# A change to a kernel

A Trainium2 kernel in Tile. Each change is traced through the code before it is run; then its result is given, and at the end why.

## The inputs

From the reference program:

~~~python
D_MODEL = 1024
BATCH = 1
SEQ = 256
DEPTH = 2
HGRN_WIDTH = D_MODEL // 2
HGRN_HEAD_DIM = 128
HGRN_HEADS = HGRN_WIDTH // HGRN_HEAD_DIM
HGRN_CHUNK = 64
HGRN_PROJ = 4 * HGRN_WIDTH
RWKV_WIDTH = D_MODEL // 2
RWKV_HEAD_DIM = 64
RWKV_HEADS = RWKV_WIDTH // RWKV_HEAD_DIM
RWKV_DECAY_LORA = 64
RWKV_AAA_LORA = 64
RWKV_GATE_LORA = 128
RWKV_LN_EPS = 64e-5
RWKV_PROJ = 3 * RWKV_WIDTH + RWKV_DECAY_LORA + RWKV_AAA_LORA + RWKV_GATE_LORA
AR_PROJ = HGRN_PROJ + RWKV_PROJ
ATTN_HEADS = 8
ATTN_HEAD_DIM = D_MODEL // ATTN_HEADS
MOBA_BLOCK = 256
MOBA_TOPK = 3
MOBA_QCHUNK = 64
ROPE_THETA = 10000.0
D_FF = 4 * D_MODEL
PLE_DIM = 256
N_EVEN = (DEPTH + 1) // 2
N_ODD = DEPTH // 2
NORM_EPS = 1e-6
DEPTH_2 = 1
CHUNK = 64
D_MIX = D_MODEL
C_CONV = D_MIX // 4
CONV_WIDTH = 31
N_HEADS = 8
HEAD_DIM = 64
D_ATT = N_HEADS * HEAD_DIM
D_Q_LAT = 256
D_KV_LAT = 128
IDX_HEADS = 8
IDX_DIM = 64
TOPK_MAX = 256
Q_BLOCK = 128
C_POOL = D_MIX // 4
POOL_WINDOWS = (2, 4, 8, 16)
N_GROUPS = 4
def setup_inputs(seed=0):
    out = dict(first_inputs(seed))
    for name, value in second_inputs(seed + 1).items():
        if name != "x":
            out[name + "_2"] = value
    return out
def setup_inputs(seed=0):
    import zlib
    import numpy as np
    out = dict(_drawn_inputs(seed))
    spreads = {}
    factors = {'hgrn_lb': 3.672,
     'hgrn_onorm': 2.802,
     'rwkv_w2': 8.0,
     'rwkv_a2': 3.958,
     'rwkv_kk': 8.0,
     'rwkv_ka': 2.883,
     'rwkv_ln_w': 3.048,
     'rwkv_ln_b': 6.899,
     'q_norm': 8.0,
     'k_norm': 8.0,
     'norm1_g_2': 8.0,
     'conv_b_2': 8.0,
     'conv_ln_g_2': 8.0,
     'conv_ln_b_2': 8.0,
     'q_norm_g_2': 8.0,
     'kv_norm_g_2': 8.0,
     'w_uq_2': 3.973,
     'w_uk_2': 3.839,
     'pool_scale_2': 7.923,
     'norm2_g_2': 6.173,
     'router_g_b_2': 8.0,
     'router_e_b_2': 8.0}
    for name, (base, spread) in spreads.items():
        noise = np.random.default_rng([zlib.crc32(name.encode()), seed]).standard_normal(out[name].shape)
        drawn = base * np.exp(spread * noise) if base else spread * noise
        out[name] = jnp.asarray(drawn.astype(out[name].dtype))
    for name, factor in factors.items():
        out[name] = (out[name] * factor).astype(out[name].dtype)
    return out
~~~

## The kernel

This version passes the check below. Parts that the changes do not touch are left out, as marked.

~~~python
from contextlib import ExitStack, nullcontext
import numpy as np
import concourse.bass as bass
import concourse.tile as tile
# ... lines 5 to 11 stand in the diff
AF = mybir.ActivationFunctionType
ALU = mybir.AluOpType
AX = mybir.AxisListType
PSUM = bass.MemoryType.PSUM
S = 256
D = 1024
KT = 8
# ... lines 19 to 23 left out
KORD = [2, 3, 4, 5, 6, 7, 0, 1]
PLACE = dict(al=0, bd00=1, bd01=2, bd10=3, bd11=4, rh=5, rx=6, vx=7, vt=8, bkt=9, Ekr0=10, Ekr1=11, Ebr0=12, Ebr1=13,
             bon=14, gt=15, hE=16, n1=17, bc=18, hq=1, hv=2, hg=3, xn0=10, xn1=11, lora=12, Lc=13, eL=14, kp=15, yy0=12, yy1=13, oo=1,
# ... lines 27 to 40 left out
def tile_body(ctx, tc, a, out, stop=None, dbg=None):
    nc = tc.nc
    V, A, G, T = nc.vector, nc.scalar, nc.gpsimd, nc.tensor
# ... lines 44 to 50 stand in the diff
    w0 = ctx.enter_context(tc.tile_pool(name="w0", bufs=1))
    pa = ctx.enter_context(tc.tile_pool(name="pa", bufs=4, space=PSUM))
    ppool = []
    def psa():
        return pa.tile([128, 512], F32, name="acc")
# ... lines 56 to 60 left out
        if dbg is not None and name in dbg:
# ... lines 62 to 64 left out
    for tb in range(2):
# ... lines 66 to 77 left out
    def col(name, i=0, n=1):
        o, _ = COLS[name]
        return cols[:, o + i:o + i + n]
    def row_bcast(pool, name, src, n, eng=None, tag=None):
        t = pool.tile([128, n], F32, name=name, tag=tag or name)
        (eng or nc.scalar).dma_start(t, src.partition_broadcast(128))
        return t
    def slab(src, k, n, parts=1):
        t = wpool[-1].tile([128, k, n], F32, name="w", tag=wturn[0], padded_shape=[128, 2048 // n, n])
        wturn.append(wturn.pop(0))
        m = n // parts
# ... lines 89 to 124 stand in the diff
        G.tensor_tensor(outap, outap, mhalf[:, :n], ALU.pow)
    def token_rstd(name, src=None):
        ss = w0.tile([128, 2, 2], F32, name="ss", bufs=2)
        src = x if src is None else src
        rs = keep.tile([128, 2], F32, name=name)
        def part(h):
            for tb in range(2):
                junk = w0.tile([128, 512], BF16, name="junk", bufs=1)
# ... lines 133 to 138 left out
    def full_rstd(name, src=None):
# ... lines 140 to 144 left out
        for k0 in range(0, len(kts), 2):
# ... lines 146 to 153 left out
    def scaled(i, dst, src, s):
        if i % 2:
            A.activation(dst, src, AF.Copy, scale=s)
        else:
            V.tensor_scalar(dst, src, s, None, op0=mult)
    def plain(i, dst, src):
        if i % 2:
            A.copy(dst, src)
# ... lines 162 to 171 stand in the diff
                part(h)
        return xT, half, finish
# ... lines 174 to 184 stand in the diff
        else:
            order = [(h, k0) for h in range(ncol // 512) for k0 in range(0, nkt, 4)]
        for h, k0 in order:
            if first:
                acc = accs[h]
# ... lines 190 to 200 stand in the diff
                    mid()
            if k0 == order[-1][1]:
                for tb in range(2):
                    consume(tb, h, acc[tb])
# ... lines 205 to 209 left out
    def out2(yT):
        acc = [[psa() for tb in range(2)] for h in range(2)]
        def rows(w, h, ks, tbs=range(2)):
# ... lines 213 to 235 stand in the diff
        yield
    cond = keep.tile([128, 8], F32, name="cond")
    mc = keep.tile([128, 3, 4, 4], F32, name="mc")
    mcf = mc.rearrange("p g (s h) i -> p (g s) (h i)", s=2)
    def modulation():
        for g in range(3):
            acc = mp[-1].tile([128, 2048], F32, name="macc")
            for k in range(KT):
                w = wm.tile([128, 2048], F32, name="wm", tag="w")
                with tc.issue_after(last[0].ins):
                    nc.sync.dma_start(w, a["mod_w"][k * 128:(k + 1) * 128, g * 2048:(g + 1) * 2048])
                for q in range(4):
                    ac, wq = acc[:, q * 512:(q + 1) * 512], w[:, q * 512:(q + 1) * 512]
# ... lines 249 to 266 left out
    def mixer0():
        es = ctx.enter_context(ExitStack())
        R = es.enter_context(tc.tile_pool(name="R0", bufs=1))
        RW = es.enter_context(tc.tile_pool(name="R0w", bufs=2))
# ... lines 271 to 279 left out
        def t2(shape, name):
            return RW.tile(shape, F32, name=name, tag="t2", bufs=5)
        dg = R.tile([128, 2, 128], F32, name="dg")
        ss = R.tile([128, 4], F32, name="ss0")
        for tb in range(2):
            junk = wsp[-1].tile([128, D], BF16, name="sq0", tag="s")
            A.activation(junk, x[:, tb, :], AF.Square, accum_out=ss[:, tb:tb + 1])
# ... lines 287 to 293 stand in the diff
        for k0 in range(0, KT, 2):
            p = psb()
            for tb in range(2):
                for i in range(2):
# ... lines 298 to 304 stand in the diff
        omu = R.tile([128, 14], F32, name="omu")
        V.tensor_scalar(omu, col("mu", 0, 14), -1.0, 1.0, op0=mult, op1=add)
        hw0 = R.tile([128, 8], F32, name="hw0")
        V.tensor_scalar(hw0, col("w0", 0, 8), 0.5, None, op0=mult)
        ka2 = R.tile([128, 8], F32, name="ka2")
        V.tensor_scalar(ka2[:, 0:4], col("k_a", 0, 4), 0.5, None, op0=mult)
        V.tensor_scalar(ka2[:, 4:8], col("k_a", 0, 4), -0.5, 1.0, op0=mult, op1=add)
# ... lines 312 to 315 left out
        V.tensor_reduce(lt[:, :, 0:1], lb3, AX.X, amax)
        V.tensor_tensor(lt[:, :, 1:4], lb3, lt[:, :, 0:1].to_broadcast([128, 4, 3]), sub)
# ... lines 318 to 322 left out
        def tick(n=1):
# ... lines 324 to 335 stand in the diff
            e = RW.tile([128, S + 1], F32, name="ext")
# ... lines 337 to 348 stand in the diff
        A.activation(gd, gd, AF.Tanh, scale=0.5)
        V.tensor_scalar(gd, gd, 0.5, 0.5, op0=mult, op1=add)
        la = w0.tile([128, 2, 4, S], F32, name="la", tag="aTh")
        kkx = w0.tile([128, 2, 4, S], F32, name="kkx", tag="aTl")
        ld, ta, kx, kk = la[:, 0], la[:, 1], kkx[:, 0], kkx[:, 1]
        for s, dst in ((0, ld), (1, ta)):
            for j2 in range(2):
                p = psb()
                for i in range(2):
                    j = 2 * j2 + i
                    T.matmul(p[:, i * 256:(i + 1) * 256], lora[:, s, j * 128:(j + 1) * 128], wa, start=True, stop=True)
                    A.activation(dst[:, j, :], p[:, i * 256:(i + 1) * 256], AF.Tanh, scale=0.5,
                                 bias=hw0[:, s * 4 + j:s * 4 + j + 1])
# ... lines 362 to 379 left out
        for j in range(4):
# ... lines 381 to 390 stand in the diff
        L4 = Lc.rearrange("p j (b s t) -> p (j b) s t", b=2, s=2)
        tot = R.tile([128, 8, 2], F32, name="tot")
        V.tensor_copy(tot, L4[:, :, :, 63])
        V.tensor_tensor(L4[:, :, 0, :], L4[:, :, 0, :], tot[:, :, 0:1].to_broadcast([128, 8, 64]), sub)
        V.tensor_tensor(ld, Lc, ld, sub)
# ... lines 396 to 398 left out
        A.activation(Lc, Lc, AF.Exp, scale=-1.0)
# ... lines 400 to 403 left out
        for j2 in range(2):
# ... lines 405 to 420 left out
        V.tensor_scalar(ta, ta, 0.5, 0.5, op0=mult, op1=add)
# ... lines 422 to 425 left out
        for m in range(2):
            for h in range(2):
# ... lines 428 to 431 left out
                V.tensor_tensor(t[s], (ta, kp)[m][s], Lc[s], mult)
# ... lines 433 to 439 stand in the diff
            G.memset(t, 0.0)
# ... lines 441 to 449 left out
        for b in range(2):
            bs = slice(b * 128, b * 128 + 128)
# ... lines 452 to 491 left out
        bon = r4([128, 4, S], "bon")
# ... lines 493 to 562 left out
        def levels():
# ... lines 564 to 585 left out
            for l in range(5, 7):
                for b in range(2):
                    for hh in range(2):
                        g = first(l, b, hh)
                        if last:
                            then(*last)
# ... lines 592 to 598 stand in the diff
        def chain():
            SAs = [t2([128, 512], f"SA{b}") for b in range(2)]
            def inner(b):
                ps = psb()
                for h in range(8):
                    hs = slice(h * 64, h * 64 + 64)
                    T.matmul(ps[:, hs], Tu[:, 8 * b + h, :], X[b][:, hs], start=True, stop=True)
                A.copy(SAs[b], ps)
# ... lines 607 to 614 left out
            for h in range(2):
                hs = slice(h * 64, h * 64 + 64)
# ... lines 617 to 626 left out
            for b in range(2):
# ... lines 628 to 649 left out
                ys.append(y)
                yield
            for b in range(2):
                bs = slice(b * 128, b * 128 + 128)
                p = psb()
                for j in range(4):
# ... lines 656 to 669 stand in the diff
            A.activation(hE[:, j, :], hE[:, j, :], AF.Ln, bias=1.0, scale=lt[:, j, 6:7])
        V.tensor_tensor(n1, hE, n1, sub)
        A.activation(hE, n1, AF.Exp)
        V.tensor_scalar(hE, hE, -0.5, 0.5, op0=mult, op1=add)
# ... lines 674 to 677 left out
        for j2 in range(2):
            def useq(i, p):
# ... lines 680 to 689 stand in the diff
        G.memset(ST, 0.0)
        for l in range(9):
            if l == 0:
                for b in range(2):
                    bs = slice(b * 128, b * 128 + 128)
                    p = psa()
                    for h in range(4):
                        T.matmul(p[:, h * 128:(h + 1) * 128], hE[:, h, bs], q[:, h, bs], start=True, stop=True)
# ... lines 698 to 744 left out
        for b in range(2):
            p = psa()
            for h in range(4):
                hs = slice(h * 128, h * 128 + 128)
# ... lines 749 to 758 left out
        hg = h4([128, 4, S], "hg")
        for j2 in range(2):
            def useg(i, p):
                j = 2 * j2 + i
                th = RW.tile([128, S], F32, name="th")
# ... lines 764 to 780 stand in the diff
        xT, half, finish = xf
# ... lines 782 to 785 left out
        acc = [[psa() for h in range(2)] for tb in range(2)]
# ... lines 787 to 822 stand in the diff
                xs = x[:, tb, h * 512:(h + 1) * 512]
                V.scalar_tensor_tensor(xs, acc[tb][h], rs2[:, tb:tb + 1], xs, op0=mult, op1=add)
        up(0)
        rows = None
        for j in range(32):
# ... lines 828 to 831 left out
            if j == 8:
                rows = ple_rows(l)
# ... lines 834 to 837 left out
        es.close()
        return rows
# ... lines 840 to 848 stand in the diff
        ss = work.tile([128, 2, 2], F32, name="pss")
# ... lines 850 to 861 stand in the diff
        G.tensor_tensor(rh, ss[:, :, 0], ss[:, :, 1], add)
        rsqrt_small(rh, rh, 1.0 / D, EPS)
        G.tensor_scalar(rh, rh, 0.5, None, op0=mult)
        for tb in range(2):
            A.activation(pg[:, tb, :], pg[:, tb, :], AF.Copy, scale=rh[:, tb:tb + 1])
        return pg, rh
    def ple(l, rows, xf, mid):
        pg, rh = rows
        xT, half, _ = xf
        half(1)
        def gate(tb, h, p):
            th = work.tile([128, 512], F32, name="th")
# ... lines 874 to 878 left out
    def attention(oT, xf):
        es = ctx.enter_context(ExitStack())
        R = es.enter_context(tc.tile_pool(name="R1", bufs=1, reuse_waits="tile"))
        RW = es.enter_context(tc.tile_pool(name="R1w", bufs=3, reuse_waits="tile"))
# ... lines 883 to 896 left out
        xT, half, finish = xf
# ... lines 898 to 961 left out
        def probs_turned(h):
            e = state[h]
            p = psb()
            for i, o in enumerate((0, 2, 1)):
                T.transpose(p[:, i * 128:(i + 1) * 128], e[:, o * 128:(o + 1) * 128], ident)
            eT = state[h] = RW.tile([128, 384], F32, name="eT", bufs=8)
            A.copy(eT, p[:, 0:384])
        def values(h):
            hs, eT = slice(h * 128, h * 128 + 128), state[h]
# ... lines 971 to 977 stand in the diff
                for f, h in plan.get(n[0], ()):
# ... lines 979 to 1004 left out
    def second(R, mcf, yT, raw, turned, last_square, ss2, consts):
        es = ctx.enter_context(ExitStack())
        R2 = es.enter_context(tc.tile_pool(name="R2", bufs=1))
        RW = es.enter_context(tc.tile_pool(name="R2w", bufs=2))
        RD = es.enter_context(tc.tile_pool(name="R2d", bufs=3))
        RL = es.enter_context(tc.tile_pool(name="R2l", bufs=1))
        def t2(name, slot):
            return R2.tile([128, 2, 16 + S], F32, name=name, tag=f"t{slot}")
# ... lines 1013 to 1033 left out
        gate1 = R.tile([128, D], F32, name="gate1", tag="gate1")
        raw[:] = turned(0)
        spread(gate1, lambda i: mcf[:, 2, i:i + 1], psa)
        raw[:] += turned(4)
        rsB = t2("rsB", 0)[:, 0, 0:S]
        p = psa()[:, 0:256]
        for tb in range(2):
            last_square(tb)
# ... lines 1042 to 1065 stand in the diff
        proj(1024, lambda i, p: A.copy(av[:, i, :], p))
        def useg(i, p):
            th = RW.tile([128, S], F32, name="cgt")
            A.activation(th, p, AF.Tanh, scale=0.5)
            V.scalar_tensor_tensor(u[:, i, 30:], th, 1.0, av[:, i, :], op0=add, op1=mult)
        proj(1280, useg)
        kib = t2("kib", 1)[:, :, 0:S]
        with tc.issue_after(after.ins):
# ... lines 1074 to 1100 left out
        for tb in range(2):
# ... lines 1102 to 1109 left out
        for tb in range(2):
            T.transpose(p[:, tb * 128:(tb + 1) * 128], ck[:, tb * 128:(tb + 1) * 128], ident)
        ks = R2.tile([128, 4], F32, name="ks")
        for tb in range(2):
# ... lines 1114 to 1116 left out
        for tb in range(2):
# ... lines 1118 to 1121 left out
        for tb in range(2):
# ... lines 1123 to 1156 left out
        for tb in range(2):
            for i in range(2):
                T.matmul(p[:, tb:tb + 1], csq[:, i, tb * 128:(tb + 1) * 128], ones[:, 0:1], start=(i == 0), stop=(i == 1))
        A.copy(rq, p[:, 0:2])
        rsqrt_small(rq, rq, 1.0 / 256, EPS)
        G.tensor_scalar(rq, rq, 0.125, None, op0=mult)
        qT = R2.tile([128, 4, S], F32, name="qT", tag="q")
        for j in range(4):
            p = psb()[:, 0:256]
            mm_feat(p, w_uq, cg, 2, j * 128)
            A.copy(qT[:, j, :], p)
# ... lines 1168 to 1174 stand in the diff
            for b in range(2):
                nk = 128 * (b + 1)
                o = 0 if b == 0 else 128
                p = psa()
                p2 = p[:, 0:2 * nk].rearrange("p (h k) -> p h k", h=2)
                T.matmul(p2, qT[:, j, b * 128:(b + 1) * 128], kbd[j][:, :, 0:nk], start=True, stop=True)
                st = RW.tile([128, 8], F32, name="dst", bufs=4)
                eb = e[:, :, o:o + nk]
# ... lines 1183 to 1195 left out
        def context(j, e):
            po = psb()
            for i in range(2):
                p = psb()
                for n, o in enumerate((0, 1, 2)):
                    T.transpose(p[:, n * 128:(n + 1) * 128], e[:, i, o * 128:(o + 1) * 128], ident)
                eT = RW.tile([128, 384], F32, name="deT")
                plain(i, eT, p[:, 0:384])
                h = 2 * j + i
                ps = po[i * 64:(i + 1) * 64, :]
# ... lines 1206 to 1212 stand in the diff
            G.memset(s2[:, :, 0:16], 0.0)
# ... lines 1214 to 1221 left out
            G.tensor_tensor(pm, pm, pe[:, :, 16:], sub)
        def pooled():
# ... lines 1224 to 1230 stand in the diff
            cv = tcv("cv")
            cv2 = tcv("cv2")[:, 0, :]
            for w in range(31):
                order = tc.issue_after(chosen.ins) if w >= W0 else nullcontext()
                with order:
# ... lines 1236 to 1265 left out
            for tb in range(2):
                V.tensor_scalar(ct[:, tb, :], p[:, tb * 256:(tb + 1) * 256], mv[:, tb, 0:1], mv[:, tb, 2:3], op0=sub, op1=mult)
# ... lines 1268 to 1272 left out
            for i in range(2):
                yh = RW.tile([128, S], F32, name="yh", tag="hf", bufs=4)
# ... lines 1275 to 1282 stand in the diff
        for j in range(4):
            e2 = soft(j + 1) if j < 3 else None
            if j == 2:
                last_product = out2(yT)
            after = context(j, e)
# ... lines 1288 to 1309 left out
        return es, lambda mid: last_product.send((mixres, mid)), rwg
    ahead, loads = [], []
    def fetch(slot, src, n=512):
        t = slot[0].tile([128, 4, 512], F32, name="ew", tag=slot[1])[:, :, 0:n]
# ... lines 1314 to 1320 stand in the diff
            k = i // 8 * 4 + i % 4
            ahead.append(fetch(slot, w[0:4, k * 128:(k + 1) * 128, :]))
# ... lines 1323 to 1347 left out
    def moe(consts, mcf, plg, rstd):
        es = ctx.enter_context(ExitStack())
        R3 = es.enter_context(tc.tile_pool(name="R3", bufs=1))
        RW = es.enter_context(tc.tile_pool(name="R3w", bufs=2))
# ... lines 1352 to 1356 left out
        for tb in range(2):
# ... lines 1358 to 1386 left out
        V.scalar_tensor_tensor(el, oh[0], BIG, el, op0=mult, op1=add)
# ... lines 1388 to 1390 left out
        for dst, e in pairs:
# ... lines 1392 to 1400 left out
        acc = [[psa() for h in range(2)] for tb in range(2)]
# ... lines 1402 to 1405 left out
        slot = R3.tile([128, 2, 2], F32, name="slot")
# ... lines 1407 to 1423 left out
        V.scalar_tensor_tensor(slot4, fl, 992.0, rsel, op0=mult, op1=add)
# ... lines 1425 to 1433 left out
        V.tensor_reduce(cmax[:, 0:1], p[:, 64:96], AX.X, amax)
        def count_rounds():
            V.tensor_tensor(cmax[:, 1:8], cmax[:, 0:1].to_broadcast([128, 7]), thr, ALU.is_gt)
# ... lines 1437 to 1443 stand in the diff
            turn[0] += 1
            return ahead.pop(0) if ahead else fetch(slot, src, n)
        def group(sl, w1, w3, w2, acc, first, last, done=None, big=None):
            oo = RW.tile([128, 2, 128], F32, name="oo", bufs=1)
            og = RW.tile([128, 2, 128], F32, name="og", bufs=1)
            if big is None:
# ... lines 1450 to 1452 left out
            for tb, (c0, c1) in enumerate(cc):
                V.tensor_scalar(oo[:, tb, :], iota, c0, rs[:, tb:tb + 1], op0=ALU.is_equal, op1=mult)
# ... lines 1455 to 1490 left out
            for c, n in ((0, 512), (512, 256), (768, 256)) if done else ((0, 512), (512, 512)):
# ... lines 1492 to 1499 left out
                for tb in range(2):
                    T.matmul(acc[tb][c // 512][:, c % 512:c % 512 + n], ogT[:, tb * 128:(tb + 1) * 128], y,
# ... lines 1502 to 1505 left out
        fr = R3.tile([128, 2], F32, name="frs")
        xf, parts, ends = [], [0, 0], []
        def done(tb, c, n):
            if not xf:
                xf[:] = [wsp[-1].tile([128, D], F32, name="xf", tag="s") for i in range(2)]
            k = parts[tb]
            parts[tb] += 1
            part = acc[tb][c // 512][:, c % 512:c % 512 + n]
            junk = w0.tile([128, 512], BF16, name="junk", bufs=1)[:, 0:n]
            A.activation(junk, part, AF.Square, accum_out=ss[:, k, tb:tb + 1])
            if c + n < D:
                V.tensor_tensor(xf[tb][:, c:c + n], part, fg[:, c:c + n], mult)
                if k == 0:
                    V.tensor_scalar(ss[:, 3, tb:tb + 1], ss[:, 0, tb:tb + 1], 1.0 / D, EPS, op0=mult, op1=add)
                else:
                    V.scalar_tensor_tensor(ss[:, 3, tb:tb + 1], ss[:, k, tb:tb + 1], 1.0 / D, ss[:, 3, tb:tb + 1],
                                           op0=mult, op1=add)
            else:
# ... lines 1524 to 1527 left out
                e1 = A.activation(xf[tb][:, 512:D], xf[tb][:, 512:D], AF.Copy, scale=fr[:, tb:tb + 1])
                ends[:] = [e0, e1]
                for hs, eng in ((slice(0, 512), nc.sync), (slice(512, D), nc.scalar)):
                    eng.dma_start(out[tb * 128:(tb + 1) * 128, hs], xf[tb][:, hs])
        fg = None
        sg = R3.tile([128, 4], F32, name="sg")
        for g in range(8):
            if g:
                V.tensor_tensor(sg, slot4, gbase[:, 4 * g:4 * g + 4], sub)
            if g == 7:
                pool, tag = slots.pop()
                fg = pool.tile([128, 2 * D], F32, name="fg", tag=tag)[:, 0:D]
                spread(fg, lambda i: col("final_g", i))
            es4 = slice(4 * g, 4 * g + 4)
            group(sg if g else slot4, a["exp_w1"][es4], a["exp_w3"][es4], a["exp_w2"][es4], acc, False, g == 7,
                  done if g == 7 else None, None if g else scratch)
            if g == 0:
                count_rounds()
        pool, tag = slots.pop()
        sums = pool.tile([128, 2, D], F32, name="sums", tag=tag)
        for i in range(2):
            with tc.issue_after(ends[i].ins):
                for h in range(2):
                    plain(i, sums[:, i, h * 512:(h + 1) * 512], acc[i][h])
        rounds = nc.values_load(cint[0:1, 0:1], min_val=0, max_val=7)
        with tc.If(rounds > 0):
# ... lines 1554 to 1564 left out
            for tb in range(2):
                o = wsp[-1].tile([128, D], F32, name="o", tag="s")
                V.scalar_tensor_tensor(o, sums[:, tb, :], rs4[:, tb:tb + 1], fg, op0=mult, op1=mult)
# ... lines 1568 to 1574 stand in the diff
    e0.close()
    RM = ctx.enter_context(tc.tile_pool(name="RM", bufs=1, reuse_waits="tile"))
    wm = ctx.enter_context(tc.tile_pool(name="wm", bufs=6, reuse_waits="tile"))
    part = modulation()
    xf = x_to_features("xT", col("mlp_norm0", 0, 8), "rsf0")
    dense_tok(aT, KT, a["w_out_ar"], D, residual, mid=lambda: xf[1](0), first=True)
    dump("x1", x)
    xp = x_to_features("aT")
    e1 = ctx.enter_context(ExitStack())
    work = e1.enter_context(tc.tile_pool(name="work1", bufs=2, reuse_waits="tile"))
    rows = ffn(0, 2, xf, lambda: xp[1](0))
    dump("x2", x)
    xa = x_to_features("xT", col("attn_norm1", 0, 8), "rs1")
# ... lines 1588 to 1594 stand in the diff
    es.close()
    e1 = ctx.enter_context(ExitStack())
    work = e1.enter_context(tc.tile_pool(name="work2", bufs=2, reuse_waits="tile"))
    dump("x4", x)
    xq = x_to_features("aT")
    rows = ffn(1, 3, xg, lambda: xq[1](0))
# ... lines 1601 to 1610 left out
    def turned(k0):
        res = []
        for k in range(k0, k0 + 4, 2):
# ... lines 1614 to 1617 left out
            res += [p[:, 0:256], p[:, 256:512]]
        return res
    def both():
        for tb in range(2):
            mean_square(ss2, tb, 0, 512, 0)
    ple(1, rows, xq, both)
# ... lines 1624 to 1631 stand in the diff
    rs3 = keep.tile([128, 2], F32, name="rs3")
# ... lines 1633 to 1640 left out
    def turn(tb, k0, n, copy):
# ... lines 1642 to 1648 left out
        for tb in range(2):
# ... lines 1650 to 1666 left out
    we = ctx.enter_context(tc.tile_pool(name="we", bufs=1, reuse_waits="tile"))
    wl = ctx.enter_context(tc.tile_pool(name="wl", bufs=1, reuse_waits="tile"))
# ... lines 1669 to 1755 left out
~~~

## The check

Each version is built for the chip and then run in the instruction-level simulator with its race detector on. The run must end, and the outputs must be finite and agree with the reference within bounds. A version can fail by a data race, a semaphore race, a deadlock, NaN or inf, wrong values, a read of memory that it has not written, or a refusal by the build. The simulator fills memory that was never written with NaN and refuses most reads of bytes that still belong to an earlier tile. Tile gives a tile its slot at its first write; tiles of one tag take their slots in the order in which the code first writes them, while other ready work may be reordered; a deadlock over slots is found when the kernel is built.

## Change 1, to the kernel above

~~~diff
--- before.py
+++ after.py
@@ -5,7 +5,6 @@
 from concourse import mybir
 from concourse._compat import with_exitstack
 F32 = mybir.dt.float32
-F32R = mybir.dt.float32r
 U8 = mybir.dt.uint8
 BF16 = mybir.dt.bfloat16
 I32 = mybir.dt.int32
@@ -44,7 +43,7 @@
     mult, add, sub, amax = ALU.mult, ALU.add, ALU.subtract, ALU.max
     const = ctx.enter_context(tc.tile_pool(name="const", bufs=1))
     keep = ctx.enter_context(tc.tile_pool(name="keep", bufs=1))
-    wpool, wturn = [], ["w0", "w1", "w2"]
+    wpool, wturn = [], ["w0", "w1", "w2", "w3", "w4", "w5"]
     wsp = []
     mp = []
     last = [None]
@@ -89,36 +88,14 @@
         for c in range(0, n, m):
             last[0] = nc.sync.dma_start(t[:, :, c:c + m], src[:, c:c + m].rearrange("(k p) n -> p k n", p=128))
         return t
-    def split_tile(src, k, n, eng=None):
-        t = wsp[-1].tile([128, 2, k, n], F32R, name="s", tag="s", padded_shape=[128, 2, 1024 // n, n])
-        hi, lo = t[:, 0], t[:, 1]
-        A.copy(hi, src)
-        (eng or V).tensor_tensor(lo, src, hi, sub)
-        return hi, lo
-    def split_rows(src, k, n, eng=None):
+    def weight_rows(src, k, n):
         t = slab(src, k, n)
-        kk = max(1, k // 2)
-        res = []
-        for k0 in range(0, k, kk):
-            hi, lo = split_tile(t[:, k0:k0 + kk, :], kk, n, eng)
-            res += [(hi[:, i, :], lo[:, i, :]) for i in range(kk)]
-        return res
-    def split_cols(src, n, eng=None):
+        return [t[:, i, :] for i in range(k)]
+    def weight_cols(src, n):
         t = slab(src, KT, n)
-        return [split_tile(t[:, :, c:c + 128], KT, 128, eng) for c in range(0, n, 128)]
-    def mm3(p, lhs, rhs, start, stop):
-        T.matmul(p, lhs[0], rhs[0], start=start, stop=False)
-        T.matmul(p, lhs[1], rhs[0], start=False, stop=False)
-        T.matmul(p, lhs[0], rhs[1], start=False, stop=stop)
-    def split(dst, i, src, scale=None, bias=None):
-        if scale is None:
-            A.copy(dst[0], src)
-            V.tensor_tensor(dst[1], src, dst[0], sub)
-        else:
-            A.activation(dst[0], src, AF.Copy, scale=scale)
-            V.scalar_tensor_tensor(dst[1], src, scale, dst[0], op0=mult, op1=sub)
-    def pair(name):
-        return (w0.tile([128, KT, S], F32R, name=name + "h"), w0.tile([128, KT, S], F32R, name=name + "l"))
+        return [t[:, :, c:c + 128] for c in range(0, n, 128)]
+    def wide(name):
+        return w0.tile([128, KT, S], F32, name=name + "h")
     def rsqrt_small(outap, inap, scale, eps):
         n = inap.shape[-1]
         G.tensor_scalar(outap, inap, scale, eps, op0=mult, op1=add)
@@ -162,10 +139,13 @@
         else:
             V.tensor_copy(dst, src)
     def x_to_features(tag, gain=None, name=None):
-        xT = pair(tag)
+        xT = wide(tag)
         part, finish = token_rstd(name) if name else (None, None)
         def ev(kt, p):
-            split((xT[0][:, kt, :], xT[1][:, kt, :]), kt, p, None if gain is None else gain[:, kt:kt + 1])
+            if gain is None:
+                plain(kt, xT[:, kt, :], p)
+            else:
+                scaled(kt, xT[:, kt, :], p, gain[:, kt:kt + 1])
         def half(h):
             transpose_tokens(lambda tb, kt: x[:, tb, kt * 128:(kt + 1) * 128], xT, list(range(4 * h, 4 * h + 4)), ev)
             if part:
@@ -174,11 +154,8 @@
     def mm_feat(p, w, act, nk, col0, m=128):
         for k in range(nk):
             T.matmul(p, w[:, k, col0:col0 + m], act[:, k, :], start=(k == 0), stop=(k == nk - 1))
-    def mm_feat3(p, w, act, nk):
-        for k in range(nk):
-            mm3(p, (w[0][:, k, :], w[1][:, k, :]), (act[0][:, k, :], act[1][:, k, :]), k == 0, k == nk - 1)
     def dense_tok(act, nkt, src, ncol, consume, steps=None, mid=None, first=False):
-        ak = act if callable(act) else lambda i, k, t: act[i][:, k, t]
+        ak = act if callable(act) else lambda k, t: act[:, k, t]
         if first:
             accs = [[psa(), psa()] for h in range(2)]
             order = [(0, 4), (1, 4), (0, 0), (1, 0)]
@@ -190,11 +167,11 @@
             elif k0 == 0:
                 acc = [psa(), psa()]
             if 1:
-                w = split_rows(src[k0 * 128:(k0 + 4) * 128, h * 512:(h + 1) * 512], 4, 512)
+                w = weight_rows(src[k0 * 128:(k0 + 4) * 128, h * 512:(h + 1) * 512], 4, 512)
                 for k in range(k0, k0 + 4):
                     for tb in range(2):
                         ts = slice(tb * 128, tb * 128 + 128)
-                        mm3(acc[tb], (ak(0, k, ts), ak(1, k, ts)), w[k - k0], k == order[0][1], k == order[-1][1] + 3)
+                        T.matmul(acc[tb], ak(k, ts), w[k - k0], start=(k == order[0][1]), stop=(k == order[-1][1] + 3))
                     if steps:
                         steps()
                 if mid and not first and h and k0 == 0:
@@ -213,23 +190,19 @@
             for tb in tbs:
                 ts = slice(tb * 128, tb * 128 + 128)
                 for k in ks:
-                    mm3(acc[h][tb], (yT[0][:, KORD[k], ts], yT[1][:, KORD[k], ts]), w[k % 2], k == 0, k == KT - 1)
+                    T.matmul(acc[h][tb], yT[:, KORD[k], ts], w[:, k % 2, h * 512:(h + 1) * 512], start=(k == 0), stop=(k == KT - 1))
         for k0 in range(0, KT, 2):
             with tc.issue_after(loads[-1].ins) if k0 > 2 else nullcontext():
                 t = slab(a["w_out2"][k0 * 128:(k0 + 2) * 128, :], 2, D)
-            w = []
-            for h in range(2):
-                hi, lo = split_tile(t[:, :, h * 512:(h + 1) * 512], 2, 512, (None, None, None, G, None, None, None, None)[k0 + h])
-                w.append([(hi[:, i, :], lo[:, i, :]) for i in range(2)])
             if k0 < 6:
                 for k in (k0, k0 + 1):
                     for h in range(2):
-                        rows(w[h], h, [k])
+                        rows(t, h, [k])
                     yield
         consume, mid = yield
         for h in range(2):
             for tb in range(2):
-                rows(w[h], h, (6, 7), [tb])
+                rows(t, h, (6, 7), [tb])
                 consume(tb, h, acc[h][tb])
                 if h and not tb:
                     mid()
@@ -287,7 +260,7 @@
         rsqrt_small(ss[:, 2:4], ss[:, 0:2], 1.0 / D, EPS)
         for tb in range(2):
             V.tensor_scalar(dg[:, tb, :], tshift[:, 0, :], col("pidx"), ss[:, 2 + tb:3 + tb], op0=ALU.is_equal, op1=mult)
-        hT = pair("xT")
+        hT = wide("xT")
         p = psb()
         for i in range(12):
             T.matmul(p[:, 0:128], ones.to_broadcast([128, 128]), ones.to_broadcast([128, 128]), start=True, stop=True)
@@ -298,7 +271,7 @@
                     T.matmul(p[:, i * 256 + tb * 128:i * 256 + tb * 128 + 128], x[:, tb, (k0 + i) * 128:(k0 + i + 1) * 128],
                              dg[:, tb, :], start=True, stop=True)
             for i in range(2):
-                split((hT[0][:, k0 + i, :], hT[1][:, k0 + i, :]), 0, p[:, i * 256:(i + 1) * 256], col("attn_norm0", k0 + i))
+                scaled(i, hT[:, k0 + i, :], p[:, i * 256:(i + 1) * 256], col("attn_norm0", k0 + i))
         A.activation(cond, col("c", 0, 8), AF.Tanh, scale=0.5)
         V.scalar_tensor_tensor(cond, cond, 1.0, col("c", 0, 8), op0=add, op1=mult)
         V.tensor_scalar(cond, cond, 0.5, None, op0=mult)
@@ -324,12 +297,11 @@
             for _ in range(n):
                 while fills and next(fills[0], fills) is fills:
                     fills.pop(0)
-        def proj(c0, use, eng=(None, None), steps=0):
+        def proj(c0, use, steps=0):
             t = slab(a["w_in_ar"][:, c0:c0 + 256], KT, 256, 2 if c0 == 3584 else 1)
             for i in range(2):
-                w = split_tile(t[:, :, i * 128:(i + 1) * 128], KT, 128, eng[i])
                 p = psa()[:, 0:256]
-                mm_feat3(p, w, hT, KT)
+                mm_feat(p, t, hT, KT, i * 128)
                 use(i, p)
                 tick(steps)
         def shifted(dst, p, t):
@@ -337,12 +309,11 @@
             G.memset(e[:, 0:1], 0.0)
             A.activation(e[:, 1:S + 1], p, AF.Copy, scale=col("mu", t))
             V.scalar_tensor_tensor(dst, p, omu[:, t:t + 1], e[:, 0:S], op0=mult, op1=add)
-        VG = (None, G)
         wa = R.tile([128, S], F32, name="wa")
         gd = R.tile([128, S], F32, name="gd")
         lora = r4([128, 2, 512], "lora")
         g2w = R.tile([128, 512], F32, name="g2w")
-        proj(3584, lambda i, p: shifted((wa, gd)[i], p, i), (None, G))
+        proj(3584, lambda i, p: shifted((wa, gd)[i], p, i))
         nc.sync.dma_start(lora, a["lora"].rearrange("p (s n) -> p s n", s=2))
         nc.sync.dma_start(g2w, a["rwkv_g2"])
         A.activation(wa[0:64, :], wa[0:64, :], AF.Tanh)
@@ -381,10 +352,10 @@
             V.tensor_scalar(rk64[:, j, :], ones64, col("r_k", j), None, op0=mult)
         V.tensor_scalar(ld, ld, -0.5 * DECAY, -0.5 * DECAY, op0=mult, op1=add)
         for j2 in range(2):
-            proj(2560 + 256 * j2, lambda i, p: shifted(kx[:, 2 * j2 + i, :], p, 2 + 2 * j2 + i), VG)
+            proj(2560 + 256 * j2, lambda i, p: shifted(kx[:, 2 * j2 + i, :], p, 2 + 2 * j2 + i))
         rx = r4([128, 4, S], "rx")
         for j2 in range(2):
-            proj(2048 + 256 * j2, lambda i, p: shifted(rx[:, 2 * j2 + i, :], p, 6 + 2 * j2 + i), VG)
+            proj(2048 + 256 * j2, lambda i, p: shifted(rx[:, 2 * j2 + i, :], p, 6 + 2 * j2 + i))
         Lc = r4([128, 4, S], "Lc")
         for j in range(4):
             V.tensor_tensor_scan(Lc[:, j, :], scan0, ld[:, j, :], 0.0, mult, add)
@@ -433,7 +404,7 @@
                 bd.append(t)
         vx = r4([128, 4, S], "vx")
         for j2 in range(2):
-            proj(3072 + 256 * j2, lambda i, p: shifted(vx[:, 2 * j2 + i, :], p, 10 + 2 * j2 + i), VG)
+            proj(3072 + 256 * j2, lambda i, p: shifted(vx[:, 2 * j2 + i, :], p, 10 + 2 * j2 + i))
         El, Tu = big(w0, "aTh", "El"), big(w0, "aTl", "Tu")
         Ql = big(wsp[-1], "s", "Ql")
         for t in (Ql, Tu):
@@ -592,7 +563,7 @@
                         last = g
                         yield
             then(*last)
-        aR = w0.tile([128, 2, 4, S], F32R, name="aR", tag="aTh")
+        aR = w0.tile([128, 4, S], F32, name="aR", tag="aTh")
         Sbd = R.tile([128, 4, 128], F32, name="Sbd")
         G.memset(Sbd[0:64, :, 64:128], 0.0)
         G.memset(Sbd[64:128, :, 0:64], 0.0)
@@ -656,14 +627,13 @@
                     T.transpose(p[:, j * 128:(j + 1) * 128], ys[b][:, j * 128:(j + 1) * 128], ident)
                 z = t2([128, 4, 128], "z")
                 V.tensor_tensor(z, p.rearrange("p (j t) -> p j t", j=4), gt[:, :, bs], mult)
-                V.tensor_tensor(z, z, bon[:, :, bs], add)
-                split((aR[:, 0, :, bs], aR[:, 1, :, bs]), 0, z)
+                V.tensor_tensor(aR[:, :, bs], z, bon[:, :, bs], add)
                 yield
         fills += [mixed(pairs(), inverse()), levels()]
         hE = h4([128, 4, S], "hE")
         n1 = h4([128, 4, S], "n1")
         for j2 in range(2):
-            proj(512 + 256 * j2, lambda i, p: V.tensor_scalar(hE[:, 2 * j2 + i, :], p, -80.0, None, op0=amax), VG, 3)
+            proj(512 + 256 * j2, lambda i, p: V.tensor_scalar(hE[:, 2 * j2 + i, :], p, -80.0, None, op0=amax), 3)
         A.activation(hE, hE, AF.Exp, scale=-1.0)
         A.activation(n1, hE, AF.Ln, bias=1.0)
         for j in range(4):
@@ -680,10 +650,10 @@
                 th = RW.tile([128, S], F32, name="th")
                 A.activation(th, p, AF.Tanh, scale=0.5)
                 V.scalar_tensor_tensor(q[:, 2 * j2 + i, :], th, 1.0, p, op0=add, op1=mult)
-            proj(256 * j2, useq, VG, 2)
+            proj(256 * j2, useq, 2)
         hv = h4([128, 2, 512], "hv")
         dense_tok(hT, KT, a["w_in_ar"][:, 1024:1536], 512, lambda tb, h, p: A.copy(hv[:, tb, :], p), steps=lambda: tick(1))
-        aH = w0.tile([128, 2, 4, S], F32R, name="aH", tag="aTl")
+        aH = w0.tile([128, 4, S], F32, name="aH", tag="aTl")
         zz = wsp[-1].tile([128, 2, 4, S], F32, name="zz", tag="s")
         zs = [zz[:, 0], zz[:, 1], r4([128, 4, S], "z2"), r4([128, 4, S], "z3")]
         ST, STx = r4([128, 2, 4, 128], "ST"), r4([128, 4, 128], "STx")
@@ -764,17 +734,15 @@
                 A.activation(th, p, AF.Tanh, scale=0.5)
                 V.scalar_tensor_tensor(th, th, 1.0, p, op0=add, op1=mult)
                 A.activation(hg[:, j, :], th, AF.Copy, scale=hon[:, j:j + 1])
-            proj(1536 + 256 * j2, useg, VG, (2,2)[j2])
+            proj(1536 + 256 * j2, useg, (2,2)[j2])
         for b in range(2):
             bs = slice(b * 128, b * 128 + 128)
             p = psa()
             for j in range(4):
                 T.transpose(p[:, j * 128:(j + 1) * 128], oo[:, b, j * 128:(j + 1) * 128], ident)
-            z = t2([128, 4, 128], "hz")
-            V.tensor_tensor(z, p.rearrange("p (j t) -> p j t", j=4), hg[:, :, bs], mult)
-            split((aH[:, 0, :, bs], aH[:, 1, :, bs]), 0, z)
+            V.tensor_tensor(aH[:, :, bs], p.rearrange("p (j t) -> p j t", j=4), hg[:, :, bs], mult)
         tick(100)
-        return lambda i, k, t: (aH, aR)[k // 4][:, i, k % 4, t], es
+        return lambda k, t: (aH, aR)[k // 4][:, k % 4, t], es
     def ffn(l, every, xf, mid):
         es = ExitStack()
         mp.append(es.enter_context(tc.tile_pool(name="mp", bufs=1, reuse_waits="tile")))
@@ -787,36 +755,30 @@
         wu, wd, us = {}, {}, {}
         def up(j):
             if j % 2 == 0:
-                for i, w in enumerate(split_cols(a["w_up"][l][:, j * 128:(j + 2) * 128], 256)):
+                for i, w in enumerate(weight_cols(a["w_up"][l][:, j * 128:(j + 2) * 128], 256)):
                     wu[j + i] = w
             p = psb()[:, 0:256]
-            mm_feat3(p, wu.pop(j), xT, KT)
+            mm_feat(p, wu.pop(j), xT, KT, 0)
             r = work.tile([128, S], F32, name="relu")
             A.activation(r, p, AF.Relu)
-            u = work.tile([128, S], F32, name="u")
-            uh = work.tile([128, S], F32R, name="uh", bufs=5)
-            ul = work.tile([128, S], F32R, name="ul", bufs=5)
-            V.scalar_tensor_tensor(u, p, 0.0, r, op0=amax, op1=mult)
-            A.copy(uh, u)
-            G.tensor_tensor(ul, u, uh, sub)
-            us[j] = uh, ul
+            us[j] = work.tile([128, S], F32, name="u", bufs=5)
+            V.scalar_tensor_tensor(us[j], p, 0.0, r, op0=amax, op1=mult)
         def down(j):
             if j % 2 == 0:
-                for i, w in enumerate(split_rows(a["w_down"][l][j * 128:(j + 2) * 128, :], 2, 1024)):
+                for i, w in enumerate(weight_rows(a["w_down"][l][j * 128:(j + 2) * 128, :], 2, 1024)):
                     wd[j + i] = w
-            w, (uh, ul) = wd.pop(j), us.pop(j)
+            w, u = wd.pop(j), us.pop(j)
             for tb in range(2):
                 ts = slice(tb * 128, tb * 128 + 128)
                 for h in range(2):
                     hs = slice(h * 512, h * 512 + 512)
-                    mm3(acc[tb][h], (uh[:, ts], ul[:, ts]), (w[0][:, hs], w[1][:, hs]), j == 0, j == 31)
+                    T.matmul(acc[tb][h], u[:, ts], w[:, hs], start=(j == 0), stop=False)
         def finish_half(h):
-            w = split_rows(a["w_down"][l][28 * 128:32 * 128, h * 512:(h + 1) * 512], 4, 512)
+            w = weight_rows(a["w_down"][l][28 * 128:32 * 128, h * 512:(h + 1) * 512], 4, 512)
             for j in range(28, 32):
-                uh, ul = us[j]
                 for tb in range(2):
                     ts = slice(tb * 128, tb * 128 + 128)
-                    mm3(acc[tb][h], (uh[:, ts], ul[:, ts]), w[j - 28], False, j == 31)
+                    T.matmul(acc[tb][h], us[j][:, ts], w[j - 28], start=False, stop=(j == 31))
                 if h and j == 29:
                     mid()
             for tb in range(2):
@@ -840,9 +802,6 @@
     def ple_rows(l):
         pT = work.tile([128, 2, S], F32, name="pT")
         nc.sync.dma_start(pT, a["pT"][l].rearrange("(k p) t -> p k t", p=128))
-        pR = work.tile([128, 2, 2, S], F32R, name="pR", bufs=1)
-        A.copy(pR[:, 0], pT)
-        V.tensor_tensor(pR[:, 1], pT, pR[:, 0], sub)
         gr = work.tile([128, D], F32, name="rowb", bufs=1)
         nc.sync.dma_start(gr, a["ple_norm"][l].partition_broadcast(128))
         pg = work.tile([128, 2, D], F32, name="pg", bufs=1)
@@ -850,12 +809,11 @@
         rh = keep.tile([128, 2], F32, name=f"rh{l}")
         w = slab(a["ple_proj"][l], 2, D)
         for h in range(2):
-            hi, lo = split_tile(w[:, :, h * 512:(h + 1) * 512], 2, 512)
             for tb in range(2):
                 p = psb()
                 ts = slice(tb * 128, tb * 128 + 128)
                 for k in range(2):
-                    mm3(p, (pR[:, 0, k, ts], pR[:, 1, k, ts]), (hi[:, k, :], lo[:, k, :]), k == 0, k == 1)
+                    T.matmul(p, pT[:, k, ts], w[:, k, h * 512:(h + 1) * 512], start=(k == 0), stop=(k == 1))
                 junk = work.tile([128, 512], BF16, name="junk2")
                 A.activation(junk, p, AF.Square, accum_out=ss[:, tb, h:h + 1])
                 V.tensor_tensor(pg[:, tb, h * 512:(h + 1) * 512], p, gr[:, h * 512:(h + 1) * 512], mult)
@@ -971,7 +929,7 @@
             p = psb()
             T.matmul(p[:, 0:256], v[:, 0, hs], eT[:, 0:256], start=True, stop=True)
             T.matmul(p[:, 128:256], v[:, 1, hs], eT[:, 256:384], start=False, stop=True, skip_group_check=True)
-            split((oT[0][:, h, :], oT[1][:, h, :]), h, p[:, 0:256])
+            plain(h, oT[:, h, :], p[:, 0:256])
         def at_steps(plan):
             n = [0]
             def hook():
@@ -1042,24 +1000,19 @@
             after = G.tensor_tensor(ss2[:, tb, 2:3], ss2[:, tb, 3:4], mhalf[:, 0:1], ALU.pow)
             T.matmul(p[:, tb * 128:(tb + 1) * 128], ss2[:, tb, 2:3].to_broadcast([128, 128]), ident, start=True, stop=True)
         A.copy(rsB, p)
-        hT = pair("xT")
+        hT = wide("xT")
         for kt in range(KT):
             t = RW.tile([128, S], F32, name="hf", bufs=4)
             V.scalar_tensor_tensor(t, raw[kt], gs[:, kt:kt + 1], rsB, op0=mult, op1=mult)
-            if kt in (3, 5, 7,):
-                A.activation(t, t, AF.Identity, bias=mcf[:, 0, kt:kt + 1])
-                V.tensor_copy(hT[0][:, kt, :], t)
+            if kt in (3, 5, 7):
+                V.tensor_scalar(hT[:, kt, :], t, mcf[:, 0, kt:kt + 1], None, op0=add)
             else:
-                A.activation(hT[0][:, kt, :], t, AF.Identity, bias=mcf[:, 0, kt:kt + 1])
-            if kt in (3, 5, 7,):
-                after = G.tensor_tensor(hT[1][:, kt, :], t, hT[0][:, kt, :], sub)
-            else:
-                V.scalar_tensor_tensor(hT[1][:, kt, :], t, mcf[:, 0, kt:kt + 1], hT[0][:, kt, :], op0=add, op1=sub)
-        def proj(c0, use, eng=None):
-            w = split_cols(a["w_z"][:, c0:c0 + 256], 256, eng)
+                A.activation(hT[:, kt, :], t, AF.Identity, bias=mcf[:, 0, kt:kt + 1])
+        def proj(c0, use):
+            w = weight_cols(a["w_z"][:, c0:c0 + 256], 256)
             for i in range(2):
                 p = psa()[:, 0:256]
-                mm_feat3(p, w[i], hT, KT)
+                mm_feat(p, w[i], hT, KT, 0)
                 use(i, p)
         G.memset(u[:, :, 0:30], 0.0)
         av = tcv("av")
@@ -1168,7 +1121,7 @@
         pe = t2("pe", 3)
         s2, s4 = t2("s2", 1), t2("s4", 2)
         G.memset(pe[:, :, 0:16], 0.0)
-        proj(1536, lambda i, p: A.copy(pe[:, i, 16:], p), G)
+        proj(1536, lambda i, p: A.copy(pe[:, i, 16:], p))
         prefetch()
         def soft(j):
             e = RD.tile([128, 2, 384], F32, name="de", tag="de")
@@ -1206,7 +1159,7 @@
                 T.matmul(ps[:, 0:256], vv[:, 0, h * 64:(h + 1) * 64], eT[:, 0:256], start=True, stop=True)
                 after = T.matmul(ps[:, 128:256], vv[:, 1, h * 64:(h + 1) * 64], eT[:, 256:384], start=False, stop=True,
                                  skip_group_check=True)
-            split((yT[0][:, 2 + j, :], yT[1][:, 2 + j, :]), j, po[:, 0:256])
+            plain(j, yT[:, 2 + j, :], po[:, 0:256])
             return after
         pm = s2[:, :, 16:]
         def pool_mean():
@@ -1224,7 +1177,7 @@
             for i in range(2):
                 p = psb()
                 T.matmul(p[:, 0:256], pool_w[:, i, :], pm[:, i, :], start=True, stop=True)
-                split((yT[0][:, 6 + i, :], yT[1][:, 6 + i, :]), i, p[:, 0:256], col("pool_scale", i))
+                scaled(i, yT[:, 6 + i, :], p[:, 0:256], col("pool_scale", i))
         def convolved():
             ckh = R2.tile([128, 2, 31], F32, name="ckh")
             V.tensor_scalar(ckh, col("conv_k", 0, 62).rearrange("p (i w) -> p i w", i=2), 0.5, None, op0=mult)
@@ -1275,8 +1228,7 @@
                 th = RW.tile([128, S], F32, name="cgt")
                 V.tensor_scalar(yh, p[:, i * 256:(i + 1) * 256], hln[:, i:i + 1], hln[:, 2 + i:3 + i], op0=mult, op1=add)
                 A.activation(th, yh, AF.Tanh)
-                V.scalar_tensor_tensor(yh, th, 1.0, yh, op0=add, op1=mult)
-                split((yT[0][:, i, :], yT[1][:, i, :]), i, yh)
+                V.scalar_tensor_tensor(yT[:, i, :], th, 1.0, yh, op0=add, op1=mult)
             yield
         conv = convolved()
         e = soft(0)
@@ -1314,7 +1266,7 @@
         loads.append(nc.sync.dma_start(t, src.rearrange("e p n -> p e n")))
         return t
     def first_slots():
-        return [(wm, "w")] * 6 + [(wpool[-1], "w0"), (wq, "w"), (wq, "w"), (w0, "xTl")]
+        return [(wm, "w")] * 6 + [(wpool[-1], "w0"), (wpool[-1], "w1"), (w0, "aTl"), (wq, "w"), (wq, "w")]
     def prefetch():
         for i, slot in enumerate(first_slots()):
             w = a["exp_w3" if i // 4 % 2 else "exp_w1"]
@@ -1437,7 +1389,7 @@
             V.tensor_reduce(cmax[:, 8:9], cmax[:, 1:8], AX.X, add)
             V.tensor_copy(cint, cmax[:, 8:9])
             V.tensor_scalar(more, slot4, -1024.0, None, op0=add)
-        slots = first_slots() + [(we, "w0"), (we, "w1"), (we, "w2"), (we, "w3"), (we, "w4"), (wpool[-1], "w2"), (wpool[-1], "w1"), (wsp[-1], "s"), (wsp[-1], "s"), (wsp[-1], "s"), (wsp[-1], "s"), (w0, "aTh"), (w0, "aTl"), (w0, "xTh"), (wl, "w")]
+        slots = first_slots() + [(we, "w0"), (we, "w1"), (we, "w2"), (we, "w3"), (we, "w4"), (wpool[-1], "w2"), (wpool[-1], "w3"), (wpool[-1], "w4"), (wpool[-1], "w5"), (wsp[-1], "s"), (wsp[-1], "s"), (w0, "aTh"), (w0, "xTh"), (wl, "w")]
         turn = [0]
         def expert(src, n=512):
             slot = slots[turn[0] % len(slots)]
@@ -1568,7 +1520,7 @@
                 nc.sync.dma_start(out[tb * 128:(tb + 1) * 128, :], o)
         es.close()
     wpool.append(ctx.enter_context(tc.tile_pool(name="wp", bufs=1)))
-    wsp.append(ctx.enter_context(tc.tile_pool(name="ws", bufs=4)))
+    wsp.append(ctx.enter_context(tc.tile_pool(name="ws", bufs=2)))
     ppool[:] = [ctx.enter_context(tc.tile_pool(name="pb", bufs=3, space=PSUM)),
                 ctx.enter_context(tc.tile_pool(name="pf", bufs=1, space=PSUM))]
     aT, e0 = mixer0()
@@ -1588,7 +1540,7 @@
     ple(0, rows, xp, lambda: xa[1](0))
     dump("x3", x)
     e1.close()
-    oT = pair("aT")
+    oT = wide("aT")
     es, hook = attention(oT, xa)
     xg = x_to_features("xT", col("mlp_norm1", 0, 8), "rsf1")
     dense_tok(oT, KT, a["w_o"], D, residual, steps=hook, mid=lambda: xg[1](0))
@@ -1624,8 +1576,8 @@
     dump("x5", x)
     e1.close()
     consts = moe_constants(ctx.enter_context(tc.tile_pool(name="RC", bufs=1, reuse_waits="tile")))
-    yT = pair("aT")
-    wturn[:] = ["w1", "w2"]
+    yT = wide("aT")
+    wturn[:] = ["w2", "w3", "w4", "w5"]
     wq = ctx.enter_context(tc.tile_pool(name="wq", bufs=2, reuse_waits="tile"))
     es, finish, rwg = second(RM, mcf, yT, raw, turned, lambda tb: mean_square(ss2, tb, 512, 512, 1), ss2, consts)
     xT = w0.tile([128, KT, S], F32, name="xT3", tag="xTh")
~~~

### Trace

1. Hunks in order.
- `F32R` is removed.
- `wturn` grows from three tags to six (`w0`..`w5` in pool `wp`, bufs=1).
- The split helpers go. `weight_rows` and `weight_cols` return slab views; `wide` gives one F32 tile `[128,8,256]` tagged name+"h".
- `dense_tok` and `out2` use one matmul per step, straight on the slab.
- mixer0: `hT = wide("xT")`; `proj` loses its `eng` parameter, and its callers are edited; `aR` and `aH` become `[128,4,S]` F32 on tags `aTh`, `aTl`.
- ffn: `u` gets bufs=5, and `down` has `stop=False`.
- `ple_rows` reads `pT` and the slab directly.
- attention and second write `oT`, `yT`, `hT` directly.
- `first_slots` and `slots` use new tags.
- Pool `ws` goes from bufs 4 to 2.
- `wturn[:]` becomes `w2..w5` before `second`.

2. Does any caller keep an old signature or `F32R`? The new mixer `proj(c0, use, steps=0)` is called with `3`, `2` and `(2,2)[j2]` in third place, which is now `steps`. Second's `proj(1536, ...)` drops `G`. `ak(k, ts)` matches the returned `lambda k, t`, and for tiles `act[:, k, t]` is used. Lines 883 to 961 and 1074 to 1100 are left out; the diff leaves them unchanged. The printed calls agree.

3. Shapes.
- `mm_feat(p, t, hT, KT, i*128)`: lhsT `t[:, k, 0:128]` or `t[:, k, 128:256]`, rhs `hT[:, k, :]` of 256 columns, output `psa()[:, 0:256]`.
- `weight_cols` views are `[128,8,128]`, read with `col0=0`.
- `out2`: `t` is `[128,2,1024]`, and `w[:, k%2, h*512:...]` gives 512 columns. The Trainium skill, PSUM — Partial Sum Buffer, allows at most 512 fp32 columns per matmul, which this meets.
- After the loop `t` is the k0=6 slab, and `rows(t, h, (6,7), [tb])` reads rows 0 and 1 of it, as `w[h]` did before.

4. Accumulation flags.
- `dense_tok` with `first`: k0 order 4, 4, 0, 0. `start` falls at k=4 for each h; `stop` at k=0+3=3. Each `accs[h][tb]` is its own bank.
- ffn: `start=(j==0)` in `down`; `finish_half` covers j=28..31 with `stop` at 31, so `down` never needed the stop.
- `ple_rows`: k=0 starts, k=1 stops.
Each group opens once and closes once.

5. Values. The three-term float32r product is replaced by one fp32 matmul on unsplit data, the same quantity. In second, `hT = t + mcf[:,0,kt]` on both branches; before, hi+lo equalled that sum. `V.tensor_scalar(hT[:,kt,:], t, mcf[...], None, op0=add)` has SBUF operands starting at partition 0. `aH = p*hg` has one PSUM input, which the same page permits for VectorE. `aR = z + bon` has two SBUF inputs, both on 128 partitions. No new GpSimd instruction reads PSUM. `scaled(i, yT[:,6+i,:], p, col("pool_scale", i))` keeps the scale.

6. `u` with bufs=5. `us[28..31]` stay live through both `finish_half` calls: four tiles. `up` runs ahead of `down`, and the old `uh`, `ul` with the same lifetime had bufs=5. The count fits.

7. Can the slab rotation deadlock now that slabs live until their matmuls end?
- ffn: `up(0)` takes one tag, `down(0)` the next, `up(2)` another. A `wu` slab dies after up(j+1), a `wd` slab after down(j+1). The `ple_proj` slab at j=8 is consumed inside `ple_rows`. At most about three are live against six tags, so a tag returns only after its readers are traced.
- second: four tags `w2..w5`. `out2` slabs for k0=0, 2, 4, 6 take four consecutive tags; the last is held until `finish`.
- `fetch` on `w2..w5` comes in moe, after `finish`. Slabs in the left-out lines between 1633 and 1666 cannot be counted.
Every printed reuse follows the last read.

8. Prefetch slots. There are eleven, as before: six `wm`, `w0`, `w1`, `aTl`, two `wq`.
- Are `w0` and `w1` free? `wturn[:] = ["w2","w3","w4","w5"]` precedes `second`, so no later slab wants them, and their last users belong to ffn(1) and ple(1).
- Is `aTl` free? Its users are `kkx`, `Tu` and `aH`; `wide("aT")` creates only `aTh`. `aH` is last read in the `w_out_ar` `dense_tok`.
- Size: `ew` is 4×512×4 = 8192 B and `kkx` is 2×4×256×4 = 8192 B.
- `xTl` no longer exists and is no longer named.

9. `slots` count. Old: 10+5+2+4+3+1 = 25. Old `first_slots` is 6+1+2+1 = 10, so step 8's "as before" is wrong: prefetch grows from 10 to 11 tiles. New: 11+5+4+2+2+1 = 25.
- Prefetch index i=10 gives `i//4%2 = 0` (exp_w1) and `k = 4+2 = 6`, continuing the pattern i=8→k4, i=9→k5. `expert` pops `ahead` first and advances `turn` either way, so positions stay aligned.
- `loads[-1]` is now a `wq` fetch.
- The tail of the list is `aTh`, `xTh`, `wl`, against the old `aTl`, `xTh`, `wl`. `fg` pops `wl` and `sums` pops `xTh`, as before.

10. Does `ws` with two slots suffice?
- mixer0: `sq0` twice, each dead after one activation. Then `Ql`, then `zz` while `levels()` may still read `Ql`: two live. `zz` needs no third slot. Lines 441 to 598 are mostly left out.
- moe: two `ew` tiles on tag `s` sit at positions 20, 21 (old: 17..20, four tiles in four slots).
- `xf` takes two slots at g=7's `done`, `xf[0]` first at tb=0. It waits for earlier `ew` tiles on `s`. The number of `expert` calls per group is left out. At 24 calls a group, g=7 starts at turn 168 with 24 slots, 168 mod 24 = 0, so `s` holds calls 20, 21: late `w2` pieces. If the third column piece uses calls 22, 23, those land on `aTh`, `xTh`, and calls 20, 21 belong to the second piece. The writes to `xf` then wait only for PE matmuls of that piece. If VectorE feeds those matmuls behind the `xf` write, a cycle is possible; Tile may reorder ready work, and the deciding lines 1455 to 1499 are left out.
- `o` in the `If` needs two slots after the stores of `xf`.

11. Space. `wp` grows 3×8 KiB; `ws` shrinks 2×8 KiB; `xTl` (8 KiB) goes; `pR`, `uh`, `ul` go. The net change is at most zero.

12. Forecast. No printed line shows a fault. The riskiest change is `ws` at bufs=2 with `xf` behind two expert tiles, a possible build deadlock that rests on unprinted lines. The riskiest new access is the prefetch into `w1` and `aTl`; `wturn[:] = ["w2", "w3", "w4", "w5"]` and `wide` naming only "h" tags close it. The version is expected to pass.

Verdict before the run: it passes the check (chance of passing: 66 in 100).

### Result

The version deadlocked.

~~~text
DeadlockException: Deadlock detected!
Tile ew_6665 (needed by I-6666, InstDMACopy from kernel.py::1266) is waiting for a slot of tag 's' of pool 'ws' (bufs=2); all of that tag's slots are held by xf_6653, xf_6654.
If the tiles on a line above must be live at the same time, raise bufs= for their tag or give some of them another tag.
  line 1704, in kernel: with _tile.TileContext(nc) as tc:
~~~

## Trying a fix

The message says that `xf_6653` and `xf_6654` fill both slots of tag `s` when `ew_6665` needs one. Step 10 lets `xf` wait for expert tiles; here an expert tile waits for `xf`. A group likely makes 16 calls for `exp_w1`/`exp_w3` and 4 per `exp_w2` piece, so g=7 starts at turn 168. After `wl` is popped, 168 mod 24 = 0, and the new list puts `s` at 20 and 21: the second piece. The first piece's `done` has already made both `xf` tiles, which stay live until the last piece. The fault needs `bufs=2` together with a list that puts `s` in a piece after the first. The repair must place both `s` entries before the first `done`: at 16 and 17. This keeps the smaller pool and matches all eleven prefetched tiles.

~~~diff
--- before.py
+++ after.py
@@ -1390,5 +1390,5 @@
             V.tensor_copy(cint, cmax[:, 8:9])
             V.tensor_scalar(more, slot4, -1024.0, None, op0=add)
-        slots = first_slots() + [(we, "w0"), (we, "w1"), (we, "w2"), (we, "w3"), (we, "w4"), (wpool[-1], "w2"), (wpool[-1], "w3"), (wpool[-1], "w4"), (wpool[-1], "w5"), (wsp[-1], "s"), (wsp[-1], "s"), (w0, "aTh"), (w0, "xTh"), (wl, "w")]
+        slots = first_slots() + [(we, "w0"), (we, "w1"), (we, "w2"), (we, "w3"), (we, "w4"), (wsp[-1], "s"), (wsp[-1], "s"), (wpool[-1], "w2"), (wpool[-1], "w3"), (wpool[-1], "w4"), (wpool[-1], "w5"), (w0, "aTh"), (w0, "xTh"), (wl, "w")]
         turn = [0]
         def expert(src, n=512):
~~~

In g=7 the `s` tiles then belong to the first piece, whose readers precede the first `xf` write; the four remaining calls likely wrap to positions 0 to 3, on `wm`. Length 25, the prefetched prefix and the popped tail stay, and no space is added. The risk is another `s` tile live in the left-out lines, or a later fault in the `If`. The fit of the message with position 20 outweighs it. Chance of passing: 84 in 100.

The patched version passed the check.

The run confirms that moving the `s` entries cures the cycle; the patched version was not run on a chip. All of the change stays, and no order edge is added. The 16 calls and 4 per piece were inferred from left-out lines and are not proven by the pass. The words "must place" and "at 16 and 17" in the try are too strict: by the same count positions 18 and 19 also belong to the first piece. The cure depends on position: another call count or list length could bring `s` back between the writes and the stores of `xf`.

## Why change 1 failed

Tiles of one tag take their slots in the order in which the code first writes them, and a slot comes free only after its tile's last use. That is Tile's rule, its first half as the check states it. In the last group the first writes of `xf` come at c=0, by `V.tensor_tensor(xf[tb][:, c:c + n], part, fg[:, c:c + n], mult)`, for both values of `tb`. The last uses are the stores to `out`, in the branch for the last column piece.

A tile of tag `s` fetched for a later piece, in between, waits for those stores, and the stores wait for the product that needs the fetched tile.

The passing kernel created `xf` in the same place, but its `bufs=4` left two slots for expert tiles beside the two of `xf`. With `bufs=2` no slot is left once both `xf` tiles are written, so no fetch on `s` may come between the first write of the second one and the stores that the fetched tile's product feeds.

On a chip. The build stops while the instructions are being ordered, so no program exists and nothing reaches a chip.

The trace in hindsight. Step 10 reached the place and reversed the order. It says of `xf`, "It waits for earlier `ew` tiles on `s`", and then "The writes to `xf` then wait only for PE matmuls of that piece". It assumed that the `ew` tiles at positions 20, 21 take their slots before `xf`, although it had assigned them to the second piece. The printed loop `((0, 512), (512, 256), (768, 256))` and the branch `if c + n < D:` put the first writes of both `xf` tiles at c=0, ahead of that piece. The figure of 24 calls a group was an assumption; it fits the message and the pass of the patched version, which prove it no further. Step 12 called this the riskiest change and still forecast a pass, repeating the reversed order in "`xf` behind two expert tiles". Step 8's "as before" was false; step 9 corrected it. The trace named no second fault, and the run of the patched version showed none.

To carry over. When `bufs` of a shared tag is lowered, find the tiles that hold its slots longest, mark their first write and last read, and count every other tile of that tag first written in between. If the holders fill all slots and their release depends on such a tile, the build deadlocks.
